# A change to a kernel

A Trainium2 kernel in raw Bass. Each change is traced through the code before it is run; then its result is given, and at the end why.

## The inputs

From the reference program:

~~~python
D_MODEL = 1024
BATCH = 1
SEQ = 512
DEPTH = 2
GRID_W = 64
CTX_LEN = 256
HEAD_DIM = 64
ATTN_HEADS = 8
KV_HEADS = 2
Q_PER_KV = ATTN_HEADS // KV_HEADS
ATTN_WIDTH = ATTN_HEADS * HEAD_DIM
KV_WIDTH = KV_HEADS * HEAD_DIM
WINDOW = 128
BLOCK = 128
FOURIER_GROUPS = 4
FOURIER_GROUP_DIM = 64
FOURIER_WIDTH = FOURIER_GROUPS * FOURIER_GROUP_DIM
CONV_GROUPS = 4
CONV_WIDTH = 256
CONV_TAPS = 3
MIX_WIDTH = ATTN_WIDTH + FOURIER_WIDTH + CONV_WIDTH
PROJ_SIZES = (ATTN_WIDTH, KV_WIDTH, KV_WIDTH, ATTN_WIDTH,
              FOURIER_WIDTH, FOURIER_WIDTH,
              CONV_WIDTH, CONV_WIDTH, CONV_WIDTH, CONV_WIDTH)
PROJ_WIDTH = 2 * ATTN_WIDTH + 2 * KV_WIDTH + 2 * FOURIER_WIDTH + 4 * CONV_WIDTH
ROPE_FREQS = HEAD_DIM // 4
ROPE_BASE = 10000.0
NORM_EPS = 1e-6
A_HEADS = 6
A_PAIRS = ((128, 1), (512, 4), (2048, 16))
B_HEADS = 4
B_QK_DIM = 32
B_V_DIM = 2 * B_QK_DIM
C_HEADS = 6
C_Q_LORA = 256
C_KV_LORA = 128
C_NOPE = 64
C_ROPE = 32
C_V = 64
ROPE_THETA = 10000.0
def setup_inputs(seed=0):
    out = dict(first_inputs(seed))
    for name, value in second_inputs(seed + 1).items():
        if name != "x":
            out[name + "_2"] = value
    return out
def setup_inputs(seed=0):
    import zlib
    import numpy as np
    out = dict(_drawn_inputs(seed))
    spreads = {}
    factors = {'b_mod': 2.918,
     'sink': 8.0,
     'conv_b': 8.0,
     'q_norm_g_2': 8.0,
     'kv_norm_g_2': 8.0,
     'diff_lambda_2': 7.142,
     'subln_g_2': 6.466}
    for name, (base, spread) in spreads.items():
        noise = np.random.default_rng([zlib.crc32(name.encode()), seed]).standard_normal(out[name].shape)
        drawn = base * np.exp(spread * noise) if base else spread * noise
        out[name] = __import__('jax').numpy.asarray(drawn.astype(out[name].dtype))
    for name, factor in factors.items():
        out[name] = (out[name] * factor).astype(out[name].dtype)
    return out
~~~

## The kernel

This version passes the check below. Parts that the changes do not touch are left out, as marked.

~~~python
from contextlib import ExitStack
import numpy as np
import concourse.bass as bass
from concourse import mybir
F32 = mybir.dt.float32
F32R = mybir.dt.float32r
ALU = mybir.AluOpType
ACT = mybir.ActivationFunctionType
AX_X = mybir.AxisListType.X
P = 128
D = 1024
KD = D // P
# ... lines 13 to 51 left out
def _rows(name, l, row, col, k, n, to=0, pitch=None):
# ... lines 53 to 110 left out
        for name, l, row, col, k, c, to, pitch in parts:
# ... lines 112 to 122 left out
        self.sem = ctx.enter_context(nc.semaphore(name))
        self.seen = seen.setdefault(name, {})
        self.count = 0
    def nth(self, key, by=1):
        self.count += by
        self.seen[key] = self.count
        return by
    def name_latest(self, key):
        self.seen[key] = self.count
    def at(self, key):
        return self.seen.get(key, 1)
# ... lines 134 to 206 left out
def _program(nc, I, out, seen):
    ctx = ExitStack()
    with ctx:
        base = -(-nc.sbuf_base // 64) * 64
        names = {}
        def at(name, shape, off, dt=F32):
            n = 4 * int(np.prod(shape[1:]))
            assert base + off + n <= nc.sbuf_usable_end, (name, off, n)
            names[name] = (off, n)
            return nc.alloc_sbuf_tensor_at(name, shape, dt, offset=base + off)
# ... lines 217 to 377 left out
        ps = ctx.enter_context(nc.psum_tensor("ps", [P, 8, 512], F32))
# ... lines 379 to 407 left out
        s_pt_b = Signal(nc, ctx, seen, "pt_b")
# ... lines 409 to 423 left out
        s_kr_all = Signal(nc, ctx, seen, "kr_all")
# ... lines 425 to 434 left out
        s_mixed = Signal(nc, ctx, seen, "mixed")
# ... lines 436 to 490 left out
        s_turned = Signal(nc, ctx, seen, "turned")
# ... lines 492 to 578 left out
        def units2():
            def unit(kind, h, i, q, k, v, mask, at_col):
                n, w = P * (i + 1), HD if kind == "b" else VW
                return dict(kind=kind, head=h, i=i, n=n, q=q[:, P * i:P * i + P], k=k[:, 0:n], vs=[v[:, j, w * h:w * h + w] for j in range(i + 1)],
                            mask=mask[:, 384 - P * i:SEQ], col=at_col + HD * h, second=False, first=False)
            pairs, others = [], []
            for h in range(B_HEADS):
                for i in SLOT_ORDER:
                    two = [unit("b", h, i, bq[:, 2 * h + m, :], bk[:, 2 * h + m, :], vb, strip(A_HEADS + h), 384) for m in range(2)]
                    two[0]["first"], two[1]["second"] = True, True
                    pairs.append(two)
            for h in range(C_HEADS):
                others += [unit("c", h, i, qc[0:QC, h, :], kc[0:QC, h, :], vc, strips_g[:, 0, :], 640) for i in SLOT_ORDER]
            for h in range(A_HEADS):
                others += [unit("a", h, i, qa[:, h, :], K_TWICE[h], va, strip(h), 0) for i in (SLOT_ORDER if h < A_HEADS - 1 else (3, 2, 1, 0))]
            u = [x for two in pairs[:EARLY // 2] for x in two]
            done = 0
            for n, two in enumerate(pairs[EARLY // 2:]):
                upto = (n + 1) * 34 // len(pairs[EARLY // 2:])
                u += two + others[done:upto]
                done = upto
            u += others[done:]
            ranks = []
            for i, x in enumerate(u):
                x["rank"] = None
                if not x["first"]:
                    x["rank"] = len(ranks)
                    ranks.append(i)
                x["sum"] = 4 * (dict(a=0, b=A_HEADS, c=A_HEADS + B_HEADS)[x["kind"]] + x["head"]) + x["i"]
            return u, ranks
        N_S, N_T, N_B = 3, 3, 5
        S_BANKS, T_BANKS, OUT_BANKS = (4, 6, 0), (2, 1, 3), (7, 5)
        UNITS, RANKS = units2()
        STEPS = len(UNITS) + N_B - 1
        FROM = N_B
        LOADS_FROM = EARLY + N_B + 1
        def probs_of(i):
            return strips[:, B_HEADS + EARLY_AT[i], :] if i < EARLY else sc2[(i - EARLY) % N_B]
        LAST = len(RANKS) - 1
        SCORED_LAST = {(u["kind"], u["head"]): i for i, u in enumerate(UNITS)}
        def turns(step):
            i = step - (N_B - 1)
            return UNITS[i]["rank"] if 0 <= i < len(UNITS) else None
        turn_step = {turns(step): step for step in range(STEPS)}
        last_of = {}
        for r, i in enumerate(RANKS):
            last_of[UNITS[i]["kind"], UNITS[i]["head"]] = r
        GROUPS, MIXED, group_of = [[]], {}, {}
        for r, i in enumerate(RANKS):
            if len(GROUPS) == 1 and len(GROUPS[0]) == XT or len([q for q in GROUPS[-1] if UNITS[RANKS[q]]["kind"] != "b"]) == XT:
                GROUPS.append([])
            GROUPS[-1].append(r)
            group_of[r] = len(GROUPS) - 1
        for g, ranks in enumerate(GROUPS):
            singles = 0
            for r in ranks:
                u = UNITS[RANKS[r]]
                if u["kind"] != "b":
                    a = VW * u["i"]
                elif g == 0:
                    a = HD * u["i"]
                else:
                    a, singles = VW * XT + HD * singles, singles + 1
                MIXED[r] = OUT_BANKS[g % 2], a
                assert a + VW <= 512
            heads = {(UNITS[RANKS[r]]["kind"], UNITS[RANKS[r]]["head"]) for r in ranks if g == 0 or UNITS[RANKS[r]]["kind"] != "b"}
            assert len(heads) == 1
        assert all(len(group) >= XT for group in GROUPS) and len(GROUPS) % 2 == 1 and GROUPS[-1][-1] == LAST
        def pt_place(y, r):
            u, landing = UNITS[RANKS[r]], raw_of((y, "up"))
            if u["kind"] == "b":
                where, a = ((pt_rows, 768), (landing, 1792), (pt_vc, 0), (landing, 1280))[u["i"]]
            elif group_of[r] % 2 == 0:
                where, a = landing, (1152, 896, 512, 0)[u["i"]]
            else:
                where, a = ((pt_rows, 640), (pt_rows, 384), (pt_rows, 0), (pt_cos, 0))[u["i"]]
            return where[:, a:a + u["n"]]
        def pt_free(r):
            u = UNITS[RANKS[r]]
            if u["kind"] == "b":
                before = [group_of[q] for q in range(r) if UNITS[RANKS[q]]["kind"] == "b" and UNITS[RANKS[q]]["i"] == u["i"]]
# ... lines 660 to 666 stand in the diff
        chunk_heads = {k: [("a", 2 * k), ("a", 2 * k + 1)] if k < 3 else [("b", 2 * (k - 3)), ("b", 2 * (k - 3) + 1)] if k < 5
                       else [("c", 2 * (k - 5)), ("c", 2 * (k - 5) + 1)] for k in range(KD)}
        turn_at = {}
        for k in (5, 6, 7, 0, 1, 2):
            e = max(out_step[w] for w in chunk_heads[k])
            if e + 4 < STEPS:
                turn_at[e + 2] = k
        REST = [k for k in (0, 1, 2, 3, 4) if k not in turn_at.values()]
        assert REST == [2, 3, 4]
        AB = (4, 6, 1, 3, 4, 6)
        BB = {"bq": (1, 3), "bk": (5, 7)}
        CB = {"kn": (6, 1, 3), "qn": (0, 4, 6)}
        VCB = (2, 1, 3, 5)
        ROTB = (5, 7)
        TURNED = {}
        for step in range(STEPS):
            if turns(step) is not None:
                TURNED["unit", turns(step)] = T_BANKS[len(TURNED) % N_T]
            if step in turn_at:
                TURNED["chunk", turn_at[step]] = T_BANKS[len(TURNED) % N_T]
        def bank_of(y, what, t):
            if what == "h":
                return 2 * (t % 2)
            return 2 * ((t + 2) % 4) if y == DEPTH else 2 * t
        CTX_BANKS = (4, 5, 0, 1)
        SIDES = (2, 3, 0, 1)
        EARLY1 = 4
        def score_at(i):
            return 1024 * (i % 2)
        def slots(y):
            return sc, pt, 1024, (2, 2, 2, 4)
        def turned_at(i):
            return (4 * 512, 6 * 512 - P)[i % 2]
        def mixed_at(i):
            return 7 * 512 + HD * (i % 2)
        assert PLAIN == SPLIT and all(split_at[(DEPTH + l, "down", 0)] == split_at[(DEPTH + l, "ff", 0)] + PLAIN for l in range(DEPTH))
        QUADS = {"A11": 0, "A12": 1, "A21": 2, "A22": 3}
        USED_BY = {"A11": "P1", "S2": "P6", "S3": "P7", "A12": "P2", "S4": "P3", "A22": "P4", "S1": "P5"}
        MAIN, EXT = ("A11", "S2", "S3", "A12"), ("S4", "A22", "S1")
        RB = ((4, 5, 2), (3, 6, 7))
        SUM_BANK = {"S1": 0, "S2": 1, "S4": 0, "S3": 1}
        def piece_of(y, j, name):
            i = split_at[(y, "ff", j % PLAIN)] % SPLIT
            if name in MAIN:
                a = PIECE * MAIN.index(name)
                return w_hi[:, i, a:a + PIECE], w_lo[:, i, a:a + PIECE]
            n = EXT.index(name)
            return ext_hi[:, j % 2, n, :], ext_lo[:, j % 2, n, :]
        def quad_of(y, j, name):
            a = PIECE * QUADS[name]
            return raw_of((y, "ff", j))[:, a:a + PIECE]
        def columns_of(block, t):
            return block[:, :, P * (t % 2):P * (t % 2) + P]
        def turned_block(g, t):
            return B[("G11", "G12", "G21", "G22")[2 * g + t // 2]]
        block = ctx.enter_context(nc.Block())
        @block.sync
        def _(sp):
            for half in range(2):
                t = 2 * half
                sp.dma_start(res[:, t:t + 2, :], I["x"][0, t * P:(t + 2) * P, :].rearrange("(t p) d -> p t d", p=P)).then_inc(s_x_landed[half].sem, 16)
            for n, (what, _) in enumerate(stream):
                if what == Q0:
                    sp.dma_start(raw_q0[:], I["tiles"][n, :, :]).then_inc(s_q0_landed.sem, 16)
                    continue
                if place[what] >= RAW:
                    before = ring[place[what] - RAW]
                    if before in FIRST:
                        sp.wait_ge(s_mm.sem, s_mm.at(("tile", before)))
                    elif before in WEIGHED:
                        sp.wait_ge(s_weigh.sem, s_weigh.at(before))
                    elif by_blocks(before):
                        sp.wait_ge(s_pool_piece.sem, s_pool_piece.at((before, "A22")))
                        sp.wait_ge(s_sum.sem, s_sum.at((before, "S3")))
                    else:
                        sp.wait_ge(s_tile_lo.sem, s_tile_lo.at(before))
                    if before[1] == "up":
                        sp.wait_ge(s_mixed.sem, s_mixed.at((before[0], len(GROUPS) - 1)))
                if what == WEIGHED[0]:
                    for dst, src in consts:
# ... lines 747 to 784 left out
        def _(pool):
# ... lines 786 to 846 left out
            for i, what in enumerate(splits):
# ... lines 848 to 866 left out
                if what[1:] == ("o", 0, 0):
# ... lines 868 to 870 left out
                    pool.tensor_tensor(kc[R, 0, :], qr[R, 1, :], tmp_c[R, 1, :], ALU.add).then_inc(s_kr_all.sem, s_kr_all.nth((what[0], 0)))
                    pool.wait_ge(s_kr_all.sem, s_kr_all.at((what[0], 0)))
                    for h in range(1, C_HEADS):
                        pool.tensor_copy(kc[R, h, :], kc[R, 0, :]).then_inc(s_kr_all.sem, s_kr_all.nth((what[0], h)))
                    pool.wait_ge(s_kr_all.sem, s_kr_all.at((what[0], C_HEADS - 1)))
# ... lines 876 to 892 left out
        def _(act):
# ... lines 894 to 997 left out
            def exp_units(y, units, at_step):
                s_, t_, width, (n_s, n_t, n_o, n_b) = slots(y)
                assert n_b == EARLY1
                for p in range(len(units) // 2):
                    if EARLY1 - 1 <= 2 * p + 2 < len(units):
                        exp1(y, units, 2 * p + 2)
                    for i in (2 * p, 2 * p + 1):
                        n, o0 = P * len(units[i]["vs"]), turned_at(i)
                        act.wait_ge(s_turned.sem, s_turned.at((y, i)))
                        if i >= 2:
                            act.wait_ge(s_mixed.sem, s_mixed.at((y, i - 2)))
# ... lines 1009 to 1277 left out
            for l in range(DEPTH):
# ... lines 1279 to 1336 left out
                def exp2(i):
                    u = UNITS[i]
                    p_ = probs_of(i)[:, 0:u["n"]]
                    act.wait_ge(s_scored.sem, s_scored.at((y, i)))
                    if u["kind"] == "b":
# ... lines 1342 to 1371 left out
                for step in range(FROM, STEPS):
                    r = turns(step)
                    if r is not None:
                        if not copied_by_vector(r):
                            act.wait_ge(s_turned.sem, s_turned.at((y, r)))
                            if pt_free(r) is not None:
                                act.wait_ge(s_mixed.sem, s_mixed.at((y, pt_free(r))))
                            act.activation(pt_place(y, r), ps[:, TURNED["unit", r], 0:UNITS[RANKS[r]]["n"]], ACT.Copy).then_inc(s_pt.sem, s_pt.nth((y, r)))
                    if step == FROM:
                        exp2(EARLY + 1)
                    if EARLY + 2 <= step < len(UNITS):
# ... lines 1383 to 1389 left out
                    if step - 1 in turn_at:
                        k = turn_at[step - 1]
                        act.wait_ge(s_aot.sem, s_aot.at((y, k)))
                        act.activation(g_hi[:, CHUNKS.index(k), :], ps[:, TURNED["chunk", k], :], ACT.Copy).then_inc(s_hi.sem, s_hi.nth((y, "m", k)))
                root((y, "sub"), 0, 16)
                split_next()
                act.wait_ge(s_mixed.sem, s_mixed.at((y, len(GROUPS) - 1)))
# ... lines 1397 to 1468 left out
        def _(pe):
# ... lines 1470 to 1529 left out
            def attend(y, units):
                s_, t_, width, (n_s, n_t, n_o, n_b) = slots(y)
                pairs = len(units) // 2
                for p in range(pairs + 1):
                    if p > 0:
# ... lines 1535 to 1545 left out
                        m.then_inc(s_mixed.sem, s_mixed.nth((y, two[0])))
                        s_mixed.name_latest((y, two[1]))
                    if p < pairs:
# ... lines 1549 to 1559 left out
                        m.then_inc(s_turned.sem, s_turned.nth((y, two[0])))
                        s_turned.name_latest((y, two[1]))
# ... lines 1562 to 1879 left out
            for l in range(DEPTH):
# ... lines 1881 to 1942 left out
                def score(i):
                    u, b = UNITS[i], S_BANKS[i % N_S]
                    pe.wait_ge(*emptied[b])
                    emptied[b] = s_scored.after((y, i))
                    if u["kind"] == "c":
                        pe.wait_ge(s_roped.sem, s_roped.at((y, 1)))
                        pe.wait_ge(s_kr_all.sem, s_kr_all.at((y, u["head"])))
                        pe.wait_ge(s_proj.sem, s_proj.at((y, "qn", 2, 1)))
                    if u["kind"] == "a":
# ... lines 1952 to 2015 left out
                def turn_chunk(k, b):
# ... lines 2017 to 2020 left out
                    else:
                        pe.wait_ge(s_o_out.sem, s_o_out.at((y, max(group_of[last_of[w]] for w in chunk_heads[k]))))
# ... lines 2023 to 2025 left out
                def mix(g):
                    kinds = {UNITS[RANKS[r]]["kind"] for r in GROUPS[g]}
# ... lines 2028 to 2034 left out
                    for r in GROUPS[g]:
                        u, (b, a), turned = UNITS[RANKS[r]], MIXED[r], pt_place(y, r)
                        if copied_by_vector(r):
                            pe.wait_ge(s_pt_b.sem, s_pt_b.at((y, r)))
# ... lines 2039 to 2044 left out
                    m.then_inc(s_mixed.sem, s_mixed.nth((y, g)))
                for i in range(EARLY + 2, EARLY + N_S):
                    score(i)
                for step in range(FROM, STEPS):
                    if EARLY + N_S <= step < len(UNITS):
                        score(step)
                    r = turns(step)
                    if r is not None:
                        i, b = RANKS[r], TURNED["unit", r]
                        if UNITS[i]["second"]:
# ... lines 2055 to 2058 left out
                        emptied[b] = s_pt_b.after((y, r)) if copied_by_vector(r) else s_pt.after((y, r))
                        for j in range(len(UNITS[i]["vs"])):
                            m = pe.transpose(ps[:, b, P * j:P * j + P], probs_of(i)[:, P * j:P * j + P], ident[:])
                        m.then_inc(s_turned.sem, s_turned.nth((y, r)))
                        if r - 2 in (group[-1] for group in GROUPS):
                            mix(group_of[r - 2])
                    if step in turn_at:
                        turn_chunk(turn_at[step], TURNED["chunk", turn_at[step]])
# ... lines 2067 to 2100 left out
                def half_rows(j, half, turned=None):
# ... lines 2102 to 2108 left out
                    for c, key in enumerate(("gate", "ffup")):
# ... lines 2110 to 2114 left out
                        if c == 0 and turned is not None:
# ... lines 2116 to 2197 left out
        def _(dve):
# ... lines 2199 to 2208 left out
            def attend(y, units, first):
# ... lines 2210 to 2221 left out
                def rows_out(i):
                    o0 = mixed_at(i)
                    dve.wait_ge(s_mixed.sem, s_mixed.at((y, i)))
# ... lines 2225 to 2230 left out
                for p in range(len(units) // 2):
                    for i in (2 * p + EARLY1, 2 * p + EARLY1 + 1):
                        if i < len(units):
                            dve.wait_ge(s_turned.sem, s_turned.at((y, i - n_b)))
# ... lines 2235 to 2551 left out
            for l in range(DEPTH):
# ... lines 2553 to 2593 left out
                def scored(i):
                    u = UNITS[i]
# ... lines 2596 to 2599 left out
                def pair(i):
                    u = UNITS[i]
# ... lines 2602 to 2604 left out
                    step(V.tensor_scalar(ratio, ratio, sums[:, u["sum"]:u["sum"] + 1], lam[:, 4:5], ALU.mult, ALU.mult))
                    V.scalar_tensor_tensor(probs_of(i)[:, 0:n], probs_of(i)[:, 0:n], ratio, probs_of(i - 1)[:, 0:n],
                                           ALU.mult, ALU.add).then_inc(s_paired.sem, s_paired.nth((y, i)))
                dve.wait_ge(s_strips_b.sem, s_strips_b.at(y))
                for i in range(4):
                    scored(i)
                dve.wait_ge(s_lam_exp.sem, s_lam_exp.at(y))
                step(V.scalar_tensor_tensor(lam[:, 4:5], lam[:, 3:4], lam[:, 2:3], lam_c[:, 0:1], ALU.subtract, ALU.add))
                for i in range(4, EARLY):
                    if i > 4:
                        dve.wait_ge(s_paired.sem, s_paired.at((y, (1, 3, 5)[i - 5])))
                    scored(i)
                    pair(2 * (i - 4) + 1)
                R = slice(HD, QC)
                for g, n in ((0, P), (1, QC)):
                    dve.wait_ge(s_rot.sem, s_rot.at((y, g)))
                    step(V.tensor_tensor(tmp_c[0:n, g, :], ps[0:n, ROTB[g], :], sin2[0:n, :], ALU.mult))
                    V.tensor_tensor(qr[0:n, g, :], qr[0:n, g, :], cos2[0:n, :], ALU.mult).then_inc(s_kr_parts.sem, s_kr_parts.nth(y))
                    dve.wait_ge(s_kr_parts.sem, s_kr_parts.count)
                    for h in range(4 * g, 4 if g == 0 else C_HEADS):
                        own = slice(32 * (h % 4), 32 * (h % 4) + 32)
                        V.tensor_tensor(qc[R, h, :], qr[own, g, :], tmp_c[own, g, :], ALU.add).then_inc(s_roped.sem, s_roped.nth((y, g)))
                def sub_norm(st):
                    o = ao[:, :, 384:640].rearrange("p t (h d) -> p t h d", d=HD)
                    sq = sq_b[:].rearrange("p (t h) d -> p t h d", t=XT)
                    if st == B_DONE + 1:
                        dve.wait_ge(s_o_out.sem, s_o_out.at((y, max(group_of[last_of["b", h]] for h in range(B_HEADS)))))
                        step(V.tensor_tensor(sq, o, o, ALU.mult))
                    if st == B_DONE + 2:
                        step(V.tensor_reduce(ssq[:, 0:16], sq_b[:], AX_X, ALU.add))
                        V.tensor_scalar(ssq[:, 0:16], ssq[:, 0:16], 1.0 / HD, 1e-5, ALU.mult, ALU.add).then_inc(s_var.sem, s_var.nth((y, "sub")))
                    if st == STEPS:
                        inverse((y, "sub"), 0, 16)
                        step(V.tensor_scalar(rstd[:, 0:16], rstd[:, 0:16], lam_c[:, 1:2], None, ALU.mult))
                        r = rstd[:, 0:16].rearrange("p (t h) -> p t h", t=XT).unsqueeze(3).broadcast_to((P, XT, B_HEADS, HD))
                        step(V.tensor_tensor(o, o, r, ALU.mult))
                        g = subln[:].unsqueeze(1).unsqueeze(1).broadcast_to((P, XT, B_HEADS, HD))
                        V.tensor_tensor(o, o, g, ALU.mult).then_inc(s_sub.sem, s_sub.nth(y))
                def rows_out2(r):
                    g = group_of[r]
                    if r != GROUPS[g][-1]:
                        return
                    b = OUT_BANKS[g % 2]
                    singles = [] if g == 0 else [q for q in GROUPS[g] if UNITS[RANKS[q]]["kind"] == "b"]
                    u = [UNITS[RANKS[q]] for q in GROUPS[g] if q not in singles][0]
                    w = HD if g == 0 else VW
                    rows = ps[:, b, 0:XT * w].rearrange("p (i d) -> p i d", d=w)
                    s0 = u["sum"] - u["i"]
                    totals = recips[:, s0:s0 + XT].unsqueeze(2)
                    if g == 0:
                        step(V.reciprocal(totals, sums[:, s0:s0 + XT].unsqueeze(2)))
                    for q in singles:
                        x = UNITS[RANKS[q]]
                        V.reciprocal(recips[:, x["sum"]:x["sum"] + 1], sums[:, x["sum"]:x["sum"] + 1]).then_inc(s_b_recip.sem, s_b_recip.nth((y, q)))
                    dve.wait_ge(s_mixed.sem, s_mixed.at((y, g)))
                    if g > 0:
                        step(V.reciprocal(totals, rows[:, :, HD:VW]))
                    m = V.tensor_tensor(ao[:, :, u["col"]:u["col"] + HD], rows[:, :, 0:HD], totals.broadcast_to((P, XT, HD)), ALU.mult)
                    for q in singles:
                        m.then_inc(s_rows_part.sem, s_rows_part.nth((y, q)))
                        x = UNITS[RANKS[q]]
                        dve.wait_ge(s_b_recip.sem, s_b_recip.at((y, q)))
                        m = V.tensor_scalar(ao[:, x["i"], x["col"]:x["col"] + HD], ps[:, b, MIXED[q][1]:MIXED[q][1] + HD],
                                            recips[:, x["sum"]:x["sum"] + 1], None, ALU.mult)
                    m.then_inc(s_o_out.sem, s_o_out.nth((y, g)))
                for st in range(EARLY, STEPS):
                    if st - 2 == EARLY + 1:
                        pair(st - 2)
                    if turns(st) is not None and turns(st) >= 3:
                        rows_out2(turns(st) - 3)
                    if EARLY + 1 < st - 2 < len(UNITS) and UNITS[st - 2]["second"]:
                        pair(st - 2)
                    if st < len(UNITS):
                        u = UNITS[st]
                        if st >= EARLY + N_B and UNITS[st - N_B]["first"]:
                            dve.wait_ge(s_paired.sem, s_paired.at((y, st - N_B + 1)))
                        elif st >= EARLY + N_B:
                            dve.wait_ge(s_turned.sem, s_turned.at((y, UNITS[st - N_B]["rank"])))
                        if u["kind"] == "c":
                            dve.wait_ge(s_causal.sem, s_causal.at(y))
# ... lines 2685 to 2690 stand in the diff
                        dve.wait_ge(s_kr_all.sem, s_kr_all.at((y, C_HEADS - 1)))
                        lo_part(g_lo[:, CHUNKS.index(k), :], ps[:, TURNED["chunk", k], :], g_hi[:, CHUNKS.index(k), :], (y, "m", k), (y, "m", k))
                assert B_DONE + 2 < STEPS
                for r in range(LAST - 2, LAST + 1):
                    rows_out2(r)
                sub_norm(STEPS)
                for n, k in enumerate(REST):
                    lo_part(g_lo[:, CHUNKS.index(k), :], ps[:, n % 4, :], g_hi[:, CHUNKS.index(k), :], (y, "m", k), (y, "m", k))
                def residual(n, ch, t, key, bank, counted=True):
                    dve.wait_ge(s_mm.sem, s_mm.at(key))
                    x_ = res[:, t, 512 * ch:512 * ch + 512]
                    V.scalar_tensor_tensor(x_, x_, ALPHA, ps[:, bank, :], ALU.mult, ALU.add).then_inc(s_resid.sem, s_resid.nth((y, n, ch, t)))
                    if counted:
                        dve.wait_ge(s_resid.sem, s_resid.at((y, n, ch, t)))
                        step(V.bn_stats(bn[:, t, ch, :], x_))
                def statistics(n, t):
                    step(V.bn_aggr(mean_var[:, t, :], bn[:, t, :, :].rearrange("p c s -> p (c s)")))
                    V.tensor_scalar(ssq[:, t:t + 1], mean_var[:, t, 1:2], LN_EPS, None, ALU.add).then_inc(s_var.sem, s_var.nth((y, n, t)))
                def norm(n, w, done, t):
                    dve.wait_ge(s_ln.sem, s_ln.at((y, n)))
                    if (n, l) == (2, DEPTH - 1) and t < XT - 1:
                        dve.wait_ge(s_root.sem, s_root.at((y, n, t)))
                        step(V.scalar_tensor_tensor(res[:, t, :], res[:, t, :], centre[:, t, 1:2], w[:, 0, :], ALU.add, ALU.mult))
                    else:
                        step(V.scalar_tensor_tensor(res[:, t, :], res[:, t, :], mean_var[:, t, 0:1], w[:, 0, :], ALU.subtract, ALU.mult))
                    inverse((y, n, t), t, 1)
                    if (n, l, t) == (2, DEPTH - 1, XT - 1):
                        for half in range(2):
                            c = slice(512 * half, 512 * half + 512)
                            V.scalar_tensor_tensor(res[:, t, c], res[:, t, c], rstd[:, t:t + 1], w[:, 1, c], ALU.mult,
                                                   ALU.add).then_inc(done.sem, done.nth((y, t, half)))
                    else:
                        V.scalar_tensor_tensor(res[:, t, :], res[:, t, :], rstd[:, t:t + 1], w[:, 1, :], ALU.mult,
                                               ALU.add).then_inc(done.sem, done.nth((y, t)))
                for t in range(XT):
                    residual(1, 0, t, (y, "o", 0, t), 4 + t)
                def block_lo_rows(t):
                    for g in range(2):
                        hi, lo = turned_block(g, t)
                        lo_part(columns_of(lo, t), ps[:, bank_of(y, "h", t) + g, :].rearrange("p (c n) -> p c n", c=4),
                                columns_of(hi, t), (y, "h", t, g), (y, "h", t, g))
                def block_sums(t):
                    b = bank_of(y, "h", t)
                    g12, g22 = (ps[:, b + g, :].rearrange("p (c n) -> p c n", c=4) for g in range(2))
                    f = {name: columns_of(f32_of[name], t) for name in f32_of}
                    if t == 2:
                        dve.wait_ge(s_block_f.sem, s_block_f.at((y, 1, 1)))
                    V.tensor_tensor(f["T1"], g12, f["G11"], ALU.subtract).then_inc(s_sum.sem, s_sum.nth((y, t, "T1")))
                    dve.wait_ge(s_sum.sem, s_sum.at((y, t, "T1")))
                    V.tensor_tensor(f["T2"], g22, f["T1"], ALU.subtract).then_inc(s_sum.sem, s_sum.nth((y, t, "T2")))
                    dve.wait_ge(s_sum.sem, s_sum.at((y, t, "T2")))
                    V.tensor_tensor(f["T3"], f["T2"], f["G11"], ALU.subtract).then_inc(s_sum.sem, s_sum.nth((y, t, "T3")))
                    V.tensor_tensor(f["T4"], f["G21"], f["T2"], ALU.subtract).then_inc(s_sum.sem, s_sum.nth((y, t, "T4")))
                def block_lo(name):
                    dve.wait_ge(s_block_hi.sem, s_block_hi.at((y, name)))
                    V.tensor_tensor(B[name][1][:], f32_of[name][:], B[name][0][:].bitcast(F32), ALU.subtract).then_inc(s_block_lo.sem, s_block_lo.nth((y, name)))
                def first_sums(j):
                    what = (y, "ff", j)
                    wait_landed(dve, what)
                    if j > PLAIN:
                        dve.wait_ge(s_piece_lo.sem, s_piece_lo.at(((y, "ff", j - 1), "S3")))
                    V.tensor_tensor(ps[:, SUM_BANK["S1"], :], quad_of(y, j, "A21"), quad_of(y, j, "A22"), ALU.add).then_inc(s_sum.sem, s_sum.nth((what, "S1")))
                    dve.wait_ge(s_sum.sem, s_sum.at((what, "S1")))
                    V.tensor_tensor(ps[:, SUM_BANK["S2"], :], ps[:, SUM_BANK["S1"], :], quad_of(y, j, "A11"), ALU.subtract).then_inc(s_sum.sem, s_sum.nth((what, "S2")))
                def last_sums(j):
                    what = (y, "ff", j)
                    dve.wait_ge(s_piece_lo.sem, s_piece_lo.at((what, "S2")))
                    V.tensor_tensor(ps[:, SUM_BANK["S4"], :], quad_of(y, j, "A12"), ps[:, SUM_BANK["S2"], :], ALU.subtract).then_inc(s_sum.sem, s_sum.nth((what, "S4")))
                    dve.wait_ge(s_sum.sem, s_sum.at((what, "S4")))
                    V.tensor_tensor(ps[:, SUM_BANK["S3"], :], quad_of(y, j, "A11"), quad_of(y, j, "A21"), ALU.subtract).then_inc(s_sum.sem, s_sum.nth((what, "S3")))
                def piece_lo(j, name):
                    what, (hi, lo) = (y, "ff", j), piece_of(y, j, name)
                    dve.wait_ge(s_piece_hi.sem, s_piece_hi.at((what, name)))
                    V.tensor_tensor(lo, ps[:, SUM_BANK[name], :], hi.bitcast(F32), ALU.subtract).then_inc(s_piece_lo.sem, s_piece_lo.nth((what, name)))
                def joined(j, name, to, product, bank, other):
                    dve.wait_ge(s_product.sem, s_product.at((y, j, product)))
                    V.tensor_tensor(to, ps[:, bank, 0:QUARTER], other, ALU.add).then_inc(s_joined.sem, s_joined.nth((y, j, name)))
                def second_sum(j):
                    dve.wait_ge(s_first_f.sem, s_first_f.at((y, j)))
                    joined(j, "U2", hid[:, j, 0:QUARTER], "P6", RB[j % 2][1], first_f[:, j % 2, :])
# ... lines 2771 to 2874 left out
def kernel(**inputs):
# ... lines 2876 to 2885 left out
    for _ in range(2):
        nc = bacc.Bacc("TRN2", target_bir_lowering=False, num_devices=1)
        aps = {n[3:]: nc.dram_tensor(n, a.shape, F32, kind="ExternalInput").ap() for n, a in arrays.items()}
        y = nc.dram_tensor("y", (1, SEQ, D), F32, kind="ExternalOutput").ap()
        _program(nc, aps, y, seen)
    return run_bass_kernel_spmd(nc, [arrays], core_ids=[0]).results[0]["y"]
~~~

## The check

Each version is built for the chip and then run in the instruction-level simulator with its race detector on. The run must end, and the outputs must be finite and agree with the reference within bounds. A version can fail by a data race, a semaphore race, a deadlock, NaN or inf, wrong values, a read of memory that it has not written, or a refusal by the build. The simulator fills memory that was never written with NaN and refuses most reads of bytes that still belong to an earlier tile.

## Change 1, to the kernel above

~~~diff
--- before.py
+++ after.py
@@ -660,7 +660,7 @@
                 return before[-1] if before else None
             return group_of[r] - 2 if group_of[r] > 2 else None
         def copied_by_vector(r):
-            return False
+            return UNITS[RANKS[r]]["kind"] == "b" and group_of[r] > 0
         ended = {what: GROUPS[group_of[r]][-1] for what, r in last_of.items()}
         out_step = {what: turn_step[r + 3] if r + 3 <= LAST else STEPS for what, r in ended.items()}
         B_DONE = max(out_step["b", h] for h in range(B_HEADS))
@@ -2685,6 +2685,12 @@
                         if u["kind"] == "a":
                             dve.wait_ge(s_strips.sem, s_strips.at(y))
                         scored(st)
+                    r = turns(st)
+                    if r is not None and copied_by_vector(r):
+                        dve.wait_ge(s_turned.sem, s_turned.at((y, r)))
+                        if pt_free(r) is not None:
+                            dve.wait_ge(s_mixed.sem, s_mixed.at((y, pt_free(r))))
+                        V.tensor_copy(pt_place(y, r), ps[:, TURNED["unit", r], 0:UNITS[RANKS[r]]["n"]]).then_inc(s_pt_b.sem, s_pt_b.nth((y, r)))
                     sub_norm(st)
                     if st - 2 in turn_at:
                         k = turn_at[st - 2]
~~~

### Trace

1. The diff, in order.
 - `copied_by_vector(r)` turns from constant False into "kind b and `group_of[r] > 0`". It selects, in printed lines, the ACT copy loop, PE's `emptied[b]` after a turn, and `mix`'s wait on `s_pt_b`.
 - The DVE loop gains, per step, a wait on `s_turned`, a wait on `s_mixed` at `pt_free(r)`, and a `tensor_copy` from a T bank (2, 1 or 3) into `pt_place(y, r)`, incrementing `s_pt_b`. It stands after `scored(st)` and before `sub_norm` and the chunk `lo_part`.

2. Coverage. PE and ACT run steps from `FROM` = 5; DVE runs from `EARLY`, which is 8 by `range(4, EARLY)` with `(1, 3, 5)[i - 5]`. Is any copy lost? A turn at step st belongs to unit st-4. Ranks 0 to 3 are units 1, 3, 5, 7, at steps 5, 7, 9, 11, and form group 0, left to ACT. The first DVE copy is rank 4 (unit 9), step 13. DVE runs to STEPS-1 as PE does, so every b rank above 3 is copied once.

3. Operands. The source is PSUM F32, one input; the destination is SBUF, n of 128 to 512 columns. DVE may read PSUM and write SBUF. 512 F32 fill one bank. ACT.Copy moved the same values before.

4. Does DVE at step 13 block PE? It waits for turn 4. PE at step 13 runs `score(13)`, whose bank needs scored(10), done. Turn 4 needs unit 9 paired: `pair(9)` is the special call at `st - 2 == EARLY + 1`, st = 11. Its T bank was used by rank 1, copied by ACT. It proceeds.

5. Then `pt_free(4)`: the earlier b rank with the same slot lies in group 0, so DVE waits for mix(0). That is issued when `r - 2` ends a group: r = 5, one rank later than the copy. Is this a cycle? Rank 5 is unit 10, the first "other" (`1 * 34 // 12` = 2 follow the pair), at step 14. PE needs `score(14)`: scored(11), done. The T bank belongs to rank 2, copied by ACT. Unit 10 was scored at DVE step 10. mix(0) needs `s_pt` of ranks 0 to 3, all ACT. Nothing printed asks for copy 4 or a later DVE step. Lines 2028 to 2034 are left out.

6. A middle trip: four slots per head put the same slot four pairs apart, about eleven others, so `pt_free` lies two or three groups back, already mixed. Had the next rank been a pair's second, at st+2, it would need `pair(st-2)`, which the DVE loop issues before the copy at st. That closes too.

7. Chunks share T banks. A chunk at step s is freed by DVE's `lo_part` at s+2, after the new copy in that step. Could turn s+2 need that bank? Turns s+1, s+2, s+3 are entries n+1, n+2, n+3, and only n+3 reuses it, at s+3 or later. Two chunks within two steps would shift this, but chunks hang on different head pairs, spaced by eight units of their kind. No cycle.

8. `rows_out2(turns(st) - 3)` waits for mix(g) with end e = r-3. mix(g) follows turn e+2 and needs copies up to e, issued by DVE in earlier steps. At the tail, ranks LAST-2 to LAST are handled after all copies. No circular wait.

9. Races on `pt_place`. b slots are pt_rows 768..896, landing 1792..2048, pt_vc, landing 1280..1792. Non-b use landing 0..1280, pt_rows 0..768, pt_cos. They are disjoint. The previous writer of a b slot may be ACT (group 0); DVE's `s_mixed` wait follows PE's read, which followed ACT's `s_pt`. `pt_free` is never None here, as group 0 filled all four slots.

10. ACT loses waits on mix(0) and b turns. Its next `s_turned` wait is of a later rank, and the Trainium skill says matmuls complete in program order, so later turns cover them. The sync load over landing waits for the last mix, which waits on `s_pt_b`.

11. PSUM: PE rewrites a T bank only after `emptied`, now `s_pt_b.after((y, r))`; DVE reads after `s_turned`. No engine pair meets in a bank. `s_pt_b` is raised by DVE alone, in rank order, matching `nth`.

12. Forecast: the riskiest access is the rank 4 copy waiting on mix(0), which the next turn issues; PE's turn 5 depends on rank 2's copy and scored(11), both earlier, so it closes. The residue is in unprinted mix waits. A pass is expected.

Verdict before the run: it passes the check (chance of passing: 85 in 100).

### Result

The version passed the check. It also gave the right result on a Trainium2 chip.

## Why change 1 passed

A near version read memory that it had not written, or went out of bounds:

~~~text
RuntimeError: Attempt to read data for sbuf tensor pt_rows_150 (id: 107) accessed memory that's potentially conflicting with
  - g_hi_118 (line 216, 
~~~

From that version to this one:

~~~diff
--- before.py
+++ after.py
@@ -661,5 +661,5 @@
             return group_of[r] - 2 if group_of[r] > 2 else None
         def copied_by_vector(r):
-            return UNITS[RANKS[r]]["kind"] == "b"
+            return UNITS[RANKS[r]]["kind"] == "b" and group_of[r] > 0
         ended = {what: GROUPS[group_of[r]][-1] for what, r in last_of.items()}
         out_step = {what: turn_step[r + 3] if r + 3 <= LAST else STEPS for what, r in ended.items()}
@@ -2689,6 +2689,4 @@
                     if r is not None and copied_by_vector(r):
                         dve.wait_ge(s_turned.sem, s_turned.at((y, r)))
-                        if r == 0:
-                            dve.wait_ge(s_kr_all.sem, s_kr_all.at((y, 0)))
                         if pt_free(r) is not None:
                             dve.wait_ge(s_mixed.sem, s_mixed.at((y, pt_free(r))))
~~~

The weak point is where the DVE loop starts. `for st in range(EARLY, STEPS)` begins at 8 (EARLY is 8 by the `pair` calls and `(1, 3, 5)[i - 5]`), while PE and ACT start at `FROM` = 5. Group 0's four turns fall at steps 5, 7, 9 and 11, so the DVE loop never meets ranks 0 and 1. `and group_of[r] > 0` leaves those four ranks to ACT; the first DVE copy is rank 4 at step 13, and every later b rank lies inside the loop.

The near version lacks that term. Ranks 0 and 1 are then copied by neither engine. Its other differing lines, the wait under `if r == 0`, never run, because the DVE loop never has `r == 0`. `mix(0)` still passes: `return self.seen.get(key, 1)` gives 1 for a rank never counted, and rank 2's copy raises `s_pt_b` to 1. The reads through `pt_place` in `mix(0)` then find bytes that no copy of ranks 0 and 1 wrote, and one b slot is in `pt_rows` (`(pt_rows, 768)`). The message reports a read of `pt_rows` whose memory belongs to `g_hi`. The reader is likely `mix(0)`, since the message is cut before naming it, and `SLOT_ORDER`, which decides which rank has that slot, is left out. The rule, every slot read needs a writer that runs, comes from the code and the message.

The trace in hindsight. The forecast was right. Step 2 decided it: it put group 0 at steps 5, 7, 9 and 11, started DVE at 8 and found each b rank above 3 copied once. It did not say that ranks 0 and 1 would have been lost without the group test, which the near run shows. Steps 4 to 8 recount correctly: rank 5 is unit 10 at step 14, `mix(0)` follows it, and its bank was rank 2's. Step 10 gives one false reason: the last `mix` does not wait on `s_pt_b`, because its group holds no b rank. Of the 48 other units 34 are shared out among the pairs, and `u += others[done:]` puts 14 more behind them. The conclusion stands, since earlier `mix` calls in PE's stream made that wait. Steps 4 and 5 rested on left-out exp and turn waits, and step 5 on left-out lines of `mix`; the pass settles the deadlock doubt about rank 4 waiting on `mix(0)`. Step 9 did not consider that `pt_rows` shares bytes with `g_hi`.

To carry over. When a copy moves to another engine, compare the first and last trips of that engine's loop with every index the selecting predicate accepts. Check also whether a wait on an index never counted falls back to a value that another increment meets.
